# Hybrid recurrent and gated-linear-attention mixer, top-two routed experts, final RMS norm

A Trainium2 kernel in raw Bass, and a series of changes to it. Each change is traced through the code, then its result is given.

The kernel runs four phases: `mixer`, `route`, `experts` and `combine`, each with its own semaphores and one instruction stream per engine. `mixer` loops over four groups of 512 tokens; TensorE fills the four PSUM tensors `big` in turn, Scalar or Vector empties them, and `Steps` counters turn named instructions into semaphore counts that a first build measures and a second build uses. `experts` loops over a run-time number of 128-row blocks: the pool engine gathers rows through `idx`, TensorE multiplies them by staged weights, and the pool engine scatters `ysb` through `place`. `combine` walks 16 tiles through four buffers; each Vector `step` adds one to `dve_steps` and waits for it, and Scalar and the sync queue wait on counts built from `PER`. The program is built twice, and the second build is run.

## The inputs

The reference program's inputs, by name, type and shape:

~~~text
x: float32 [1, 2048, 1024]
norm_mix: float32 [1, 1024]
w_in: float32 [1, 1024, 2576]
conv_w: float32 [1, 4, 512]
conv_b: float32 [1, 512]
w_rg_a: float32 [1, 8, 64, 64]
b_rg_a: float32 [1, 8, 64]
w_rg_x: float32 [1, 8, 64, 64]
b_rg_x: float32 [1, 8, 64]
rg_lambda: float32 [1, 512]
rg_norm: float32 [1, 512]
w_alpha_up: float32 [1, 16, 256]
b_alpha: float32 [1, 256]
gla_norm: float32 [1, 128]
w_out: float32 [1, 1024, 1024]
norm_ffn: float32 [1, 1024]
w_router_group: float32 [1, 1024, 4]
b_router_group: float32 [1, 4]
w_router_expert: float32 [1, 1024, 32]
b_router_expert: float32 [1, 32]
w_exp_gate: float32 [1, 32, 1024, 1024]
w_exp_up: float32 [1, 32, 1024, 1024]
w_exp_down: float32 [1, 32, 1024, 1024]
norm_final: float32 [1024]
~~~

## The kernel

This version passes the check below. Parts that the changes do not touch are left out, as marked.

~~~python
from contextlib import ExitStack
import concourse.bass as bass
from concourse import mybir
F32 = mybir.dt.float32
F32R = mybir.dt.float32r
I32 = mybir.dt.int32
U32 = mybir.dt.uint32
ALU = mybir.AluOpType
ACT = mybir.ActivationFunctionType
AX = mybir.AxisListType.X
P = 128
D = 1024
SEQ = 2048
KT = D // P
RG = 512
CT = RG // P
CONV = 4
HEADS = 4
DK = 64
DV = 128
HP = HEADS * DK // P
RANK = 16
CHUNK = 64
GT = 512
GROUPS = SEQ // GT
TT = GT // P
TILES = SEQ // P
NCH = GT // CHUNK
NG = 4
EPG = 8
NE = NG * EPG
NR = NG + NE
EPS = 1e-6
BLOCKS = (SEQ * 2 + NE * (P - 1) + P - 1) // P
SLOTS = (BLOCKS + 1) * P
GATE_NORM = 16.0
C_RG = 8.0
COL_X, COL_Y, COL_Q, COL_K, COL_V, COL_G, COL_A = 0, 512, 1024, 1280, 1536, 2048, 2560
IN_W = 2576
class Steps:
    def __init__(self, sem, known):
        self.sem, self.known = sem, known
        self.n, self.base, self.per, self.g = 0, 0, None, None
        self.marks = {}
    def begin_loop(self, g):
        self.base, self.n, self.g = self.n, 0, g
        self.ahead, self.marks = self.marks, {}
    def tick(self, name=None):
        self.n += 1
        if name is not None:
            assert name not in self.marks, name
            self.marks[name] = self.n
        return self.sem, 1
    def now(self):
        if self.g is None:
            return self.sem, self.n
        return self.sem, self.base + self.known.get("per", 1) * self.g + self.n
    def at(self, name, g):
        return self.sem, self.known.get("base", 0) + self.known.get("per", 1) * g + self.known.get(name, 1)
    def before(self, name):
        return self.sem, self.known.get("ahead", {}).get(name, 1)
    def table(self):
        return {**self.marks, "base": self.base, "per": self.n, "ahead": self.ahead}
RESULTS = ([(f"T{k}", "AV"[k % 2]) for k in range(KT)]
# ... lines 65 to 75 left out
ORDER = [r for r, _ in RESULTS]
EMPTIED_BY = dict(RESULTS)
def build(nc, T, known):
    tables = {}
    x_rows = T["x"].rearrange("b s d -> (b s) d")
    out_rows = T["out"].rearrange("b s d -> (b s) d")
    w_in = T["w_in"][0].rearrange("(k p) n -> p k n", p=P)
    h_dram = nc.dram_tensor("h_rows", (SEQ, D), F32, kind="Internal").ap()
    hn_dram = nc.dram_tensor("hn_rows", (SEQ, D), F32, kind="Internal").ap()
    slot_dram = nc.dram_tensor("slot_rows", (SLOTS, 2), I32, kind="Internal").ap()
    y_dram = nc.dram_tensor("y_rows", (2 * SEQ + SLOTS, D), F32, kind="Internal").ap()
    with ExitStack() as ctx:
        def keep_sb(name, shape, dt=F32):
            return ctx.enter_context(nc.sbuf_tensor(name, shape, dt))
        def sem(name):
            return ctx.enter_context(nc.semaphore(name))
        ident = keep_sb("ident", [P, P])
        ones = keep_sb("ones", [P, P])
        logits = keep_sb("logits", [P, TILES, NR])
        nffn = keep_sb("nffn", [P, KT])
        mixer(nc, T, known, tables, x_rows, w_in, h_dram, hn_dram, ident, ones, logits, nffn, sem)
        dest = keep_sb("dest", [P, TILES, 2], I32)
        wts = keep_sb("wts", [P, TILES, 2])
        btab = keep_sb("btab", [P, 2 * (BLOCKS + 1) + 1], I32)
        route(nc, slot_dram, ident, ones, logits, dest, wts, btab, sem)
        experts(nc, T, slot_dram, hn_dram, y_dram, ident, nffn, btab, sem)
        combine(nc, T, h_dram, y_dram, out_rows, wts, sem)
    return tables
def mixer(nc, T, known, tables, x_rows, w_in, h_dram, hn_dram, ident, ones, logits, nffn, sem):
    with ExitStack() as ctx:
        def sb(name, shape, dt=F32):
            return ctx.enter_context(nc.sbuf_tensor(name, shape, dt))
        def ps(name, shape, dt=F32):
            return ctx.enter_context(nc.psum_tensor(name, shape, dt))
# ... lines 110 to 175 left out
        S = {k: Steps(sem(f"m_steps_{k}"), known.get(k, {})) for k in "PAV"}
        PE_, A_, V_ = S["P"], S["A"], S["V"]
        def now_in(E, g):
            return E.now()
# ... lines 180 to 183 left out
        N_CONST = 15 + CONV + 4
        @block.sync
        def _(sync):
            def ring_load(i):
                c = tile_cols[i % 12]
                sync.dma_start(ring[:, i % 4], w_in[:, :, c:c + P]).then_inc(wring_in[i % 4], 16)
            def const(dst, src):
                sync.dma_start(dst, src, allow_slow_non_contiguous=True).then_inc(consts_in, 16)
# ... lines 192 to 219 left out
            with sync.Fori(0, GROUPS) as g:
# ... lines 221 to 233 left out
                for t in range(2):
                    sync.wait_ge(h_out[t], 64 * g)
                    sync.dma_start(hres[t], x_rows[bass.ds(g * GT + t * P, P), :]).then_inc(hres_in[t], 16)
                for t in range(TT):
                    sync.wait_ge(*V_.at(f"h{t}", g))
                    sync.dma_start(h_dram[bass.ds(g * GT + t * P, P), :], hres[t % 2]).then_inc(h_out[t % 2], 16)
                    sync.wait_ge(*V_.at(f"hn{t}", g))
                    sync.dma_start(hn_dram[bass.ds(g * GT + t * P, P), :], hn2[t % 2]).then_inc(h_out[t % 2], 16)
                    if t + 2 < TT:
                        sync.wait_ge(h_out[t % 2], 64 * g + 32)
                        sync.dma_start(hres[t % 2], x_rows[bass.ds(g * GT + (t + 2) * P, P), :]).then_inc(hres_in[t % 2], 16)
            for i in range(2):
                sync.wait_ge(h_out[i], 64 * GROUPS)
            sync.wait_ge(x_in, 16 * (GROUPS + 1))
            sync.wait_ge(wvg_in, 16 * (2 * GROUPS + 1))
            for i in range(4):
                sync.wait_ge(wring_in[i], 16 * (3 * GROUPS + 1))
        @block.gpsimd
        def _(pool):
            nc.gpsimd.memset(bd[:], 0.0).then_inc(prep, 1)
            nc.gpsimd.memset(ident[:], 0.0).then_inc(consts_made, 1)
            nc.gpsimd.memset(ones[:], 1.0).then_inc(consts_made, 1)
            nc.gpsimd.memset(attmask, 1.0).then_inc(consts_made, 1)
            nc.gpsimd.memset(restart[:], 1.0).then_inc(consts_made, 1)
            pool.wait_ge(consts_made, 4)
            nc.gpsimd.memset(restart[:].rearrange("p (n c) -> p n c", c=CHUNK)[:, :, 0:1], 0.0).then_inc(consts_made, 1)
            nc.gpsimd.affine_select(out=ident[:], in_=ident[:], compare_op=ALU.not_equal, fill=1.0, base=0,
                                    pattern=[[-1, P]], channel_multiplier=1).then_inc(consts_made, 1)
            am = attmask.rearrange("p (h i) -> p h i", h=HEADS)
            nc.gpsimd.affine_select(out=am, in_=am, compare_op=ALU.is_ge, fill=0.0, base=0,
                                    pattern=[[0, HEADS], [1, P]], channel_multiplier=-1).then_inc(consts_made, 1)
            pool.wait_ge(consts_made, 7)
            nc.gpsimd.memset(am[0:CHUNK, :, CHUNK:P], 0.0).then_inc(consts_made, 1)
            pool.wait_ge(consts_in, 16 * N_CONST)
            pool.wait_ge(wout_in, 16)
            for k in range(KT):
                s = rgn[:, k:k + 1] if k < CT else glan[:]
                nc.gpsimd.tensor_scalar(wout[:, k], wout[:, k], s, None, ALU.mult).then_inc(wout_scaled, 1)
        @block.scalar
        def _(act):
            A = A_
            def own():
                act.wait_ge(*A.now())
            act.wait_ge(consts_in, 16 * N_CONST)
            nc.scalar.activation(sp[:, 0], lam[:], ACT.Abs).then_inc(*A.tick("p0"))
            own()
            nc.scalar.activation(sp[:, 1], sp[:, 0], ACT.Exp, scale=-1.0).then_inc(*A.tick("p1"))
            own()
            nc.scalar.activation(sp[:, 2], sp[:, 1], ACT.Ln, bias=1.0).then_inc(*A.tick("p2"))
# ... lines 283 to 292 left out
            with act.Fori(0, GROUPS) as g:
                A.begin_loop(g)
                def empty(name, dst, **kw):
                    i = ORDER.index(name)
                    func = kw.pop("func", ACT.Copy)
                    act.wait_ge(*PE_.at(name, g))
                    own()
                    nc.scalar.activation(dst, kw.pop("src", big[i % 4][:]), func, **kw).then_inc(*A.tick(kw_name(name)))
                def kw_name(name):
                    return "e:" + name if EMPTIED_BY[name] == "A" else "a:" + name
                for i in range(2):
                    act.wait_ge(h_out[i], 64 * g)
                for k in range(0, KT, 2):
                    empty(f"T{k}", hnT[:, k], scale=nmix[:, k:k + 1])
# ... lines 307 to 313 left out
                own()
                nc.scalar.activation(z1[:], z1[:], ACT.Exp, scale=-1.0).then_inc(*A.tick())
                own()
                nc.scalar.activation(z1[:], z1[:], ACT.Ln, bias=1.0).then_inc(*A.tick("ln"))
                def gates(c):
# ... lines 319 to 322 left out
                    own()
                    nc.scalar.activation(at_, rt, ACT.Exp, scale=sp[:, 0, c:c + 1]).then_inc(*A.tick())
                    nc.scalar.activation(th, rt, ACT.Tanh, scale=sp[:, 3, c:c + 1]).then_inc(*A.tick(f"th{c}"))
                    act.wait_ge(*V_.at(f"oma{c}", g))
                    own()
# ... lines 328 to 330 left out
                own()
                nc.scalar.activation(z1[:], bb[:], ACT.Exp, scale=1.0 / GATE_NORM).then_inc(*A.tick("eb"))
                nc.scalar.activation(z2[:], bb[:], ACT.Exp, scale=-1.0 / GATE_NORM).then_inc(*A.tick("enb"))
                last = bb[:].rearrange("p a (n c) -> p a n c", c=CHUNK)[:, :, :, CHUNK - 1]
                nc.scalar.activation(dc[:], last, ACT.Exp, scale=1.0 / GATE_NORM).then_inc(*A.tick("dc"))
                gates(1)
                act.wait_ge(*V_.at("bend", g))
                own()
                nc.scalar.activation(z1[:], z1[:], ACT.Exp, scale=1.0 / GATE_NORM).then_inc(*A.tick("eend"))
                for c in range(CT):
                    empty(f"Y{c}", yr[:, c], func=ACT.Gelu_apprx_tanh)
# ... lines 342 to 353 left out
                for t in range(TT):
                    act.wait_ge(*PE_.at(f"o{t}", g))
                    nc.scalar.activation(ot[:, t], op[:], ACT.Copy).then_inc(*A.tick(f"o{t}"))
                    own()
                    for h in range(HEADS):
                        j = 32 + t * HEADS + h
                        nc.scalar.activation(junk[:, 0:DV] if h % 2 else junk[:, DV:2 * DV], ot[:, t, h * DV:(h + 1) * DV],
                                             ACT.Square, accum_out=stat[:, j:j + 1]).then_inc(*A.tick(f"os{t}{h}"))
                        own()
                act.wait_ge(*V_.at("oms", g))
                own()
                nc.scalar.activation(stat[:, 64:84], stat[:, 64:84], ACT.Sqrt).then_inc(*A.tick("ort"))
                for t in range(TT):
                    empty(f"YT{t}", qk[:, :, t * P:(t + 1) * P], src=big[ORDER.index(f"YT{t}") % 4][:].rearrange("p (h t) -> p h t", h=HEADS))
                for t in range(TT + 1):
                    if t < TT:
                        act.wait_ge(*V_.at(f"h{t}", g))
                        own()
                        nc.scalar.activation(junk, hres[t % 2], ACT.Square, accum_out=stat[:, 16 + t:17 + t]).then_inc(*A.tick(f"hsq{t}"))
                        act.wait_ge(*V_.at(f"hms{t}", g))
                        own()
                        nc.scalar.activation(stat[:, 20 + t:21 + t], stat[:, 20 + t:21 + t], ACT.Sqrt).then_inc(*A.tick(f"hrt{t}"))
                    if t:
                        i = ORDER.index(f"H{t-1}0")
                        act.wait_ge(*PE_.at(f"H{t-1}0", g))
                        own()
                        for k in range(4):
                            nc.scalar.activation(hn2T[:, k], big[i % 4][:, k * P:(k + 1) * P], ACT.Copy,
                                                 scale=nffn[:, k:k + 1]).then_inc(*A.tick(f"e:H{t-1}0" if k == 3 else None))
                tables["A"] = A.table()
        @block.vector
        def _(dve):
            V = V_
            def own():
                dve.wait_ge(*V.now())
            def op1(name, fn, *a, **k):
                own()
                fn(*a, **k).then_inc(*V.tick(name))
            nc.vector.memset(xr[:, :, 0:CONV - 1], 0.0).then_inc(*V.tick())
            nc.vector.memset(hcar[:], 0.0).then_inc(*V.tick())
            nc.vector.memset(att[:], 0.0).then_inc(*V.tick())
            nc.vector.memset(st[:], 0.0).then_inc(*V.tick("zeroed"))
            dve.wait_ge(consts_made, 8)
            nc.vector.tensor_copy(keepm[:], attmask).then_inc(*V.tick())
            dve.wait_ge(*A_.before("p2"))
            nc.vector.tensor_scalar(sp[:, 1], lam[:], -1.0, 0.0, ALU.mult, ALU.max).then_inc(*V.tick())
            own()
            nc.vector.tensor_tensor(sp[:, 1], sp[:, 1], sp[:, 2], ALU.add).then_inc(*V.tick())
            own()
            nc.vector.tensor_scalar(sp[:, 0], sp[:, 1], -C_RG, None, ALU.mult).then_inc(*V.tick())
            nc.vector.tensor_scalar(sp[:, 3], sp[:, 1], C_RG, None, ALU.mult).then_inc(*V.tick("sp"))
            def norm_rows(n):
                dve.wait_ge(hn_stat, (TT + 1) * n + TT)
                dve.wait_ge(hn_ready, TT * n)
                nc.vector.tensor_scalar(stat[:, 4:8], stat[:, 0:4], 1.0 / D, EPS, ALU.mult, ALU.add).then_inc(hn_rs, 1)
                dve.wait_ge(hn_stat, (TT + 1) * (n + 1))
                nc.vector.reciprocal(stat[:, 12:16], stat[:, 8:12]).then_inc(hn_rs, 1)
                dve.wait_ge(hn_rs, 2 * n + 2)
                for t in range(TT):
                    nc.vector.tensor_scalar(xs[:, t], xs[:, t], stat[:, 12 + t:13 + t], None, ALU.mult).then_inc(hn_ready, 1)
            norm_rows(0)
            with dve.Fori(0, GROUPS) as g:
                V.begin_loop(g)
                def result(name):
                    dve.wait_ge(*PE_.at(name, g))
                    own()
                    return big[ORDER.index(name) % 4]
                for i in range(2):
                    dve.wait_ge(h_out[i], 64 * g)
                for k in range(1, KT, 2):
                    b = result(f"T{k}")
                    nc.vector.tensor_scalar(hnT[:, k], b[:], nmix[:, k:k + 1], None, ALU.mult).then_inc(*V.tick(f"e:T{k}"))
                for c in range(CT):
                    dve.wait_ge(*A_.at(f"e:X{c}", g))
                    own()
                    nc.vector.tensor_scalar(xc[:, c], xr[:, c, 0:GT], cw[:, c, 0:1], cb[:, c:c + 1], ALU.mult, ALU.add).then_inc(*V.tick())
                    for j in range(1, CONV):
                        own()
                        nc.vector.scalar_tensor_tensor(xc[:, c], xr[:, c, j:j + GT], cw[:, c, j:j + 1], xc[:, c],
                                                       ALU.mult, ALU.add).then_inc(*V.tick(f"xc{c}" if j == CONV - 1 else None))
                own()
                nc.vector.tensor_copy(xr[:, :, 0:CONV - 1], xr[:, :, GT:GT + CONV - 1]).then_inc(*V.tick("halo"))
                for c in range(HP):
                    b = result(f"L{c}")
                    dve.wait_ge(*A_.at(f"a:L{c}", g))
                    nc.vector.tensor_scalar(z2[:, c], b[:], bal[:, c:c + 1], 0.0, ALU.add, ALU.min).then_inc(*V.tick(f"e:L{c}"))
# ... lines 440 to 442 left out
                for c in range(HP):
                    own()
                    nc.vector.tensor_tensor_scan(bb[:, c], restart[:], z2[:, c], 0.0, ALU.mult, ALU.add).then_inc(*V.tick("b" if c == HP - 1 else None))
                def rg(c):
                    dve.wait_ge(*A_.at(f"th{c}", g))
# ... lines 448 to 471 left out
                for c in range(HP):
                    bc = bb[:, c].rearrange("p (n c) -> p n c", c=CHUNK)
                    nc.vector.tensor_tensor(z1[:, c].rearrange("p (n c) -> p n c", c=CHUNK),
                                            bc[:, :, CHUNK - 1:CHUNK].to_broadcast([P, NCH, CHUNK]), bc,
                                            ALU.subtract).then_inc(*V.tick("bend" if c else None))
                rg(1)
                dve.wait_ge(*A_.at("eend", g))
# ... lines 479 to 506 left out
                for t in range(TT):
                    for ch in range(2):
# ... lines 509 to 518 left out
                        for c in range(HP):
                            nc.vector.scalar_tensor_tensor(st[:, (j + 1) % 2, c], st[:, j % 2, c], dc[:, c, j:j + 1],
                                                           kvp[:, ch, c], ALU.mult, ALU.add).then_inc(*V.tick(f"st{j+1}" if c else None))
                        if ch == 0 and t + 1 < TT:
                            keep(t + 1)
# ... lines 524 to 531 left out
                for t in range(TT):
                    for h in range(HEADS):
                        cs = slice(h * DV, (h + 1) * DV)
                        j = 64 + t * HEADS + h
                        nc.vector.scalar_tensor_tensor(ot[:, t, cs], ot[:, t, cs], stat[:, j:j + 1], sg[:, t, cs],
                                                       ALU.mult, ALU.mult).then_inc(*V.tick(f"on{t}" if h == HEADS - 1 else None))
                for t in range(TT + 1):
                    if t < TT:
# ... lines 540 to 553 left out
                        if t >= 2:
                            dve.wait_ge(h_out[t % 2], 64 * g + 32)
                            dve.wait_ge(*PE_.at(f"H{t-2}1", g))
                        nc.vector.tensor_scalar(hn2[t % 2], hres[t % 2], stat[:, 24 + t:25 + t], None, ALU.mult).then_inc(*V.tick(f"hn{t}"))
                    if t:
                        b = result(f"H{t-1}1")
                        for k in range(4):
                            nc.vector.tensor_scalar(hn2T[:, 4 + k], b[:, k * P:(k + 1) * P], nffn[:, 4 + k:5 + k], None,
                                                    ALU.mult).then_inc(*V.tick(f"e:H{t-1}1" if k == 3 else None))
                        b = result(f"R{t-1}")
                        if t < TT:
                            nc.vector.tensor_tensor(logits[:, bass.ds(g * TT + t - 1, 1), :], b[:, 0:NR].rearrange("p (a n) -> p a n", a=1),
                                                    rbias[:].rearrange("p (a n) -> p a n", a=1), ALU.add).then_inc(*V.tick(f"e:R{t-1}"))
                        else:
                            nc.vector.tensor_tensor(logits[:, bass.ds(g * TT + t - 1, 1), :], b[:, 0:NR].rearrange("p (a n) -> p a n", a=1),
                                                    rbias[:].rearrange("p (a n) -> p a n", a=1), ALU.add).then_inc(group_done, 1)
                tables["V"] = V.table()
        @block.tensor
        def _(pe):
            pe.wait_ge(consts_made, 8)
            pe.wait_ge(consts_in, 16 * N_CONST)
            with pe.Fori(0, GROUPS) as g:
                PE_.begin_loop(g)
                def bank(name):
                    i = ORDER.index(name)
                    if i >= 4:
                        E = A_ if EMPTIED_BY[ORDER[i - 4]] == "A" else V_
                        pe.wait_ge(*E.at("e:" + ORDER[i - 4], g))
                    return big[i % 4]
                pe.wait_ge(group_done, g)
                pe.wait_ge(hn_ready, TT * (g + 1))
                for k in range(KT):
                    b = bank(f"T{k}")
# ... lines 587 to 598 left out
                def tokens(n, t):
                    b = bank(f"{n}{t}")
                    pe.wait_ge(wvg_in, 32 * g + (16 if n == "V" else 32))
                    for k in range(KT):
                        m = nc.tensor.matmul(b[:], hnT[:, k, t * P:(t + 1) * P], wvg[:, k], start=(k == 0), stop=(k == KT - 1))
                    m.then_inc(*PE_.tick(f"{n}{t}"))
                def gates(c):
                    for i, n in enumerate((f"GA{c}", f"GX{c}")):
                        b = bank(n)
                        pe.wait_ge(*V_.at(f"xc{c}", g))
                        nc.tensor.matmul(b[:], bd[:, i, c], xc[:, c], start=True, stop=True).then_inc(*PE_.tick(n))
# ... lines 610 to 643 left out
                def rows_apart():
                    pe.wait_ge(*PE_.now())
                    pe.sem_inc(passed_p, 1)
# ... lines 647 to 753 left out
def route(nc, slot_dram, ident, ones, logits, dest, wts, btab, sem):
    with ExitStack() as ctx:
        def sb(name, shape, dt=F32):
            return ctx.enter_context(nc.sbuf_tensor(name, shape, dt))
# ... lines 758 to 787 left out
        rk = ctx.enter_context(nc.psum_tensor("rk", [P, TILES * NE], F32))
        tot = ctx.enter_context(nc.psum_tensor("tot", [P, TILES * NE], F32))
# ... lines 790 to 799 left out
        @block.gpsimd
        def _(pool):
            nc.gpsimd.memset(earlier[:], 1.0).then_inc(tables_made, 1)
            nc.gpsimd.iota(no_rows[:, :, 0], [[0, SLOTS // P]], base=0, channel_multiplier=0).then_inc(tables_made, 1)
            nc.gpsimd.iota(no_rows[:, :, 1], [[1, SLOTS // P]], base=2 * SEQ, channel_multiplier=SLOTS // P).then_inc(tables_made, 1)
            nc.gpsimd.iota(gdesc[:], [[-1, NG]], base=NG, channel_multiplier=0,
                           allow_small_or_imprecise_dtypes=True).then_inc(tables_made, 1)
            nc.gpsimd.iota(edesc[:], [[-1, EPG]], base=EPG, channel_multiplier=0,
                           allow_small_or_imprecise_dtypes=True).then_inc(tables_made, 1)
            nc.gpsimd.iota(blk[:], [[1, BLOCKS + 1]], base=0, channel_multiplier=0,
                           allow_small_or_imprecise_dtypes=True).then_inc(tables_made, 1)
            nc.gpsimd.iota(rows[:, :, :, 0], [[P, TILES], [0, 2]], base=0, channel_multiplier=1).then_inc(tables_made, 1)
            nc.gpsimd.iota(rows[:, :, :, 1], [[2 * P, TILES], [1, 2]], base=0, channel_multiplier=2).then_inc(tables_made, 1)
            pool.wait_ge(tables_made, 8)
            nc.gpsimd.affine_select(out=earlier[:], in_=earlier[:], compare_op=ALU.is_gt, fill=0.0, base=0,
                                    pattern=[[1, P]], channel_multiplier=-1).then_inc(tables_made, 1)
            pool.wait_ge(dest_ready, 1)
            pool.wait_ge(slots_zeroed, 16)
            for t in range(TILES):
                for k in range(2):
                    nc.gpsimd.indirect_dma_start(slot_dram, bass.IndirectOffsetOnAxis(dest[:, t, k:k + 1], 0),
                                                 rows[:, t, k], None).then_inc(slots_written, 16)
            pool.wait_ge(slots_written, 16 * 2 * TILES)
        @block.sync
        def _(sync):
            sync.wait_ge(tables_made, 8)
            sync.dma_start(slot_dram.rearrange("(p a) o -> p (a o)", p=P), no_rows[:].rearrange("p a o -> p (a o)")).then_inc(slots_zeroed, 16)
            sync.wait_ge(slots_zeroed, 16)
        @block.scalar
        def _(act):
            act.wait_ge(exp_in, 1)
            nc.scalar.activation(gx[:], gx[:], ACT.Exp).then_inc(exps, 1)
            act.wait_ge(exp_in, 2)
            nc.scalar.activation(mx[:], mx[:], ACT.Exp).then_inc(exps, 1)
        @block.vector
        def _(dve):
            n = [0]
            def step(ins, signal=None):
                if signal is not None:
                    ins.then_inc(signal, 1)
                else:
                    n[0] += 1
                    ins.then_inc(dve_steps, 1)
                    dve.wait_ge(dve_steps, n[0])
            def bc(ap, shape):
                return ap.to_broadcast(shape)
            v = nc.vector
# ... lines 847 to 910 left out
        def _(pe):
            pe.wait_ge(tables_made, 9)
            pe.wait_ge(ohs_ready, 1)
            b = both[:].rearrange("p t e -> p (t e)")
            nc.tensor.matmul(rk[:], earlier[:], b, start=True, stop=True).then_inc(counted, 1)
            nc.tensor.matmul(tot[:], ones[:], b, start=True, stop=True).then_inc(counted, 1)
def experts(nc, T, slot_dram, hn_dram, y_dram, ident, nffn, btab, sem):
    KU = 4
    UNITS = 12
    STAGE = 3
    UW = KU * 512
    with ExitStack() as ctx:
        def sb(name, shape, dt=F32):
            return ctx.enter_context(nc.sbuf_tensor(name, shape, dt))
        def ps(name, shape):
            return ctx.enter_context(nc.psum_tensor(name, shape, F32))
# ... lines 927 to 962 left out
        def unit(u):
            if u < 8:
                n, r = divmod(u, 4)
                return ("gate", "up")[r % 2], n, r // 2
            return "down", None, u - 8
        def unit_rows(u, e):
            kind, n, q = unit(u)
            if kind == "down":
                w = T["w_exp_down"][0].rearrange("e (k p) n -> e p k n", p=P)
                return w[bass.ds(e, 1), :, 2 * q:2 * q + 2, :].rearrange("e p k n -> p (e k) n")
            w = T["w_exp_" + kind][0].rearrange("e (k p) n -> e p k n", p=P)
            return w[bass.ds(e, 1), :, KU * q:KU * q + KU, n * 512:(n + 1) * 512].rearrange("e p k n -> p (e k) n")
        def count_of_blocks(eng):
            return eng.value_load(btab[0:1, 2 * (BLOCKS + 1):], min_val=1, max_val=BLOCKS)
        block = ctx.enter_context(nc.Block())
        @block.sync
        def _(sync):
            n_blocks = count_of_blocks(sync)
            def dst(u):
                kind = unit(u)[0]
                k = 2 if kind == "down" else KU
                return raw[:, u].rearrange("p (k n) -> p k n", k=k)
            first = sync.value_load(btab[0:1, 0:1], min_val=0, max_val=NE - 1)
            for u in range(UNITS):
                sync.dma_start(dst(u), unit_rows(u, first)).then_inc(w_in[u], 16)
            with sync.Fori(0, n_blocks) as b:
                e = sync.value_load(btab[0:1, bass.ds(b + 1, 1)], min_val=0, max_val=NE - 1)
                new = sync.value_load(btab[0:1, bass.ds(b + BLOCKS + 2, 1)], min_val=0, max_val=1)
                srcs = [unit_rows(u, e) for u in range(UNITS)]
                for u in range(UNITS):
                    sync.wait_ge(hi_made, UNITS * b + u + 1)
                    sync.wait_ge(lo_made, UNITS * b + u + 1)
                    sync.dma_start(dst(u), srcs[u], cond=new > 0).then_inc(w_in[u], 16)
            for u in range(UNITS):
                sync.wait_ge(w_in[u], 16 * (n_blocks + 1))
            sync.sem_inc(passed_s, 1)
        @block.gpsimd
        def _(pool):
            n_blocks = count_of_blocks(pool)
            def gather(b):
                nc.gpsimd.dma_start(idx[:], slot_dram[bass.ds(b * P, P), :]).then_inc(idx_in, 16)
                pool.wait_ge(idx_in, 16 * (b + 1))
                pool.sem_inc(passed_g, 1)
                nc.gpsimd.indirect_dma_start(xg[:], None, hn_dram, bass.IndirectOffsetOnAxis(idx[:, 0:1], 0)).then_inc(rows_in, 16)
            gather(0)
            with pool.Fori(0, n_blocks) as b:
                pool.wait_ge(rows_in, 16 * (b + 1))
                pool.wait_ge(y_stored, 16 * b)
                pool.sem_inc(passed_g, 1)
                nc.gpsimd.tensor_copy(place[:], idx[:, 1:2]).then_inc(place_kept, 1)
                pool.wait_ge(place_kept, b + 1)
                pool.wait_ge(x_turned, 2 * (b + 1))
                gather(b + 1)
                pool.wait_ge(y_out_a, b + 1)
                pool.wait_ge(y_out_v, b + 1)
                pool.sem_inc(passed_g, 1)
                nc.gpsimd.indirect_dma_start(y_dram, bass.IndirectOffsetOnAxis(place[:, 0:1], 0), ysb[:], None).then_inc(y_stored, 16)
            pool.wait_ge(rows_in, 16 * (n_blocks + 1))
            pool.wait_ge(y_stored, 16 * n_blocks)
        @block.scalar
        def _(act):
            n_blocks = count_of_blocks(act)
            def split(u, b):
                act.wait_ge(w_in[u], 16 * (b + 1))
                act.wait_ge(stage_free, UNITS * b + u + 1)
                nc.scalar.activation(whi[:, u % STAGE], raw[:, u], ACT.Copy).then_inc(hi_made, 1)
            def x_parts(b):
                for q in range(2):
                    act.wait_ge(x_turned, 2 * b + q + 1)
                    for k in range(4):
                        kk = 4 * q + k
                        nc.scalar.activation(xhi[:, kk], tp[q][:, k * P:(k + 1) * P], ACT.Copy,
                                             scale=nffn[:, kk:kk + 1]).then_inc(x_hi, 1)
            def gelu(n, b):
                act.wait_ge(stage_free, STAGE + UNITS * b + 4 * (n + 1))
                act.wait_ge(h_turned, 2 * b)
                nc.scalar.activation(hb[:, n * 512:(n + 1) * 512], gate[n][:], ACT.Gelu_apprx_tanh).then_inc(gelu_done, 1)
            def h_part(n, b):
                act.wait_ge(h_turned, 2 * b + n + 1)
                nc.scalar.activation(hhi[:, 4 * n:4 * n + 4], tp[n][:].rearrange("p (k t) -> p k t", k=4), ACT.Copy).then_inc(h_hi, 1)
            x_parts(0)
            with act.Fori(0, n_blocks) as b:
                for u in range(8):
                    split(u, b)
                    if u == 5:
                        gelu(0, b)
                split(8, b)
                gelu(1, b)
                h_part(0, b)
                split(9, b)
                h_part(1, b)
                x_parts(b + 1)
                split(10, b)
                split(11, b)
                act.wait_ge(stage_free, STAGE + UNITS * (b + 1))
                act.wait_ge(y_stored, 16 * b)
                nc.scalar.activation(ysb[:, 0:512], yp[0][:], ACT.Copy).then_inc(y_out_a, 1)
        @block.vector
        def _(dve):
            n_blocks = count_of_blocks(dve)
            def split(u, b):
                dve.wait_ge(hi_made, UNITS * b + u + 1)
                nc.vector.tensor_tensor(wlo[:, u % STAGE], raw[:, u], whi[:, u % STAGE].bitcast(F32), ALU.subtract).then_inc(lo_made, 1)
            def x_parts(b):
                for q in range(2):
                    for k in range(4):
                        kk = 4 * q + k
                        dve.wait_ge(x_hi, KT * b + 4 * (q + 1))
                        nc.vector.scalar_tensor_tensor(xlo[:, kk], tp[q][:, k * P:(k + 1) * P], nffn[:, kk:kk + 1],
                                                       xhi[:, kk].bitcast(F32), ALU.mult, ALU.subtract).then_inc(x_lo, 1)
            def h_half(n, b):
                dve.wait_ge(gelu_done, 2 * b + n + 1)
                hs = hb[:, n * 512:(n + 1) * 512]
                nc.vector.tensor_tensor(hs, up[n][:], hs, ALU.mult).then_inc(h_done, 1)
            def h_part(n, b):
                dve.wait_ge(h_hi, 2 * b + n + 1)
                nc.vector.tensor_tensor(hlo[:, 4 * n:4 * n + 4], tp[n][:].rearrange("p (k t) -> p k t", k=4),
                                        hhi[:, 4 * n:4 * n + 4].bitcast(F32), ALU.subtract).then_inc(h_lo, 1)
            x_parts(0)
            with dve.Fori(0, n_blocks) as b:
                for u in range(8):
                    split(u, b)
                    if u == 5:
                        h_half(0, b)
                split(8, b)
                h_half(1, b)
                h_part(0, b)
                split(9, b)
                h_part(1, b)
                x_parts(b + 1)
                split(10, b)
                split(11, b)
                dve.wait_ge(stage_free, STAGE + UNITS * (b + 1))
                dve.wait_ge(y_stored, 16 * b)
                nc.vector.tensor_copy(ysb[:, 512:D], yp[1][:]).then_inc(y_out_v, 1)
        @block.tensor
        def _(pe):
            n_blocks = count_of_blocks(pe)
            def turn_x(b):
                pe.wait_ge(rows_in, 16 * (b + 1))
                for q in range(2):
                    if q == 0:
                        pe.wait_ge(h_lo, 2 * b)
                    for k in range(4):
                        kk = 4 * q + k
                        m = nc.tensor.transpose(tp[q][:, k * P:(k + 1) * P], xg[:, kk * P:(kk + 1) * P], ident[:])
                    m.then_inc(x_turned, 1)
            def turn_h(n, b):
                pe.wait_ge(h_done, 2 * b + n + 1)
                pe.wait_ge(x_lo, KT * (b + 1))
                for k in range(4):
                    m = nc.tensor.transpose(tp[n][:, k * P:(k + 1) * P], hb[:, (4 * n + k) * P:(4 * n + k + 1) * P], ident[:])
                m.then_inc(h_turned, 1)
            def three(out, ahi, alo, u, col, first, last):
                s = slice(col * 512, (col + 1) * 512)
                nc.tensor.matmul(out, ahi, whi[:, u % STAGE, s], start=first, stop=False)
                nc.tensor.matmul(out, ahi, wlo[:, u % STAGE, s], start=False, stop=False)
                return nc.tensor.matmul(out, alo, whi[:, u % STAGE, s], start=False, stop=last)
            def run_unit(u, b):
                kind, n, q = unit(u)
                pe.wait_ge(lo_made, UNITS * b + u + 1)
                if kind == "down":
                    if u == 8:
                        pe.wait_ge(y_out_a, b)
                        pe.wait_ge(y_out_v, b)
                    for k in range(2):
                        kk = 2 * q + k
                        for nn in range(2):
                            m = three(yp[nn][:], hhi[:, kk], hlo[:, kk], u, 2 * k + nn, kk == 0, kk == KT - 1)
                else:
                    out = (gate if kind == "gate" else up)[n]
                    for k in range(KU):
                        kk = KU * q + k
                        m = three(out[:], xhi[:, kk], xlo[:, kk], u, k, kk == 0, kk == KT - 1)
                return m
            pe.sem_inc(stage_free, STAGE)
            turn_x(0)
            with pe.Fori(0, n_blocks) as b:
                pe.wait_ge(x_lo, KT * (b + 1))
                for u in range(UNITS):
                    if u == 8:
                        turn_h(0, b)
                        pe.wait_ge(h_lo, 2 * b + 1)
                    if u == 10:
                        pe.wait_ge(h_lo, 2 * b + 2)
                    m = run_unit(u, b)
                    m.then_inc(stage_free, 1)
                    if u == 8:
                        turn_h(1, b)
                    if u == 9:
                        turn_x(b + 1)
def combine(nc, T, h_dram, y_dram, out_rows, wts, sem):
    BUF = 4
    with ExitStack() as ctx:
        def sb(name, shape, dt=F32):
            return ctx.enter_context(nc.sbuf_tensor(name, shape, dt))
        h = sb("c_h", [P, BUF, D])
        y = sb("c_y", [P, BUF, 2, D])
        o = sb("c_o", [P, BUF, D])
        nf = sb("c_nf", [P, D])
        stt = sb("c_st", [P, 4 * TILES])
        nf_in = sem("c_nf_in")
        h_in = [sem(f"c_h_in{i}") for i in range(BUF)]
        y_in = [sem(f"c_y_in{i}") for i in range(BUF)]
        out_st = [sem(f"c_out{i}") for i in range(BUF)]
        dve_steps = sem("c_dve_steps")
        sq_done = sem("c_sq_done")
        rt_done = sem("c_rt_done")
        PER = 5
        block = ctx.enter_context(nc.Block())
        @block.sync
        def _(sync):
            sync.dma_start(nf[:], T["norm_final"].rearrange("(a d) -> a d", a=1).partition_broadcast(P)).then_inc(nf_in, 16)
            for t in range(TILES):
                if t >= BUF:
                    sync.wait_ge(dve_steps, PER * (t - BUF + 1))
                sync.dma_start(h[:, t % BUF], h_dram[t * P:(t + 1) * P, :]).then_inc(h_in[t % BUF], 16)
                sync.dma_start(y[:, t % BUF], y_dram[2 * t * P:2 * (t + 1) * P, :].rearrange("(p k) d -> p k d", k=2)).then_inc(y_in[t % BUF], 16)
        @block.scalar
        def _(act):
            for t in range(TILES):
                i = t % BUF
                act.wait_ge(dve_steps, PER * t + 2)
                nc.scalar.activation(y[:, i, 0], h[:, i], ACT.Square, accum_out=stt[:, t:t + 1]).then_inc(sq_done, 1)
                act.wait_ge(dve_steps, PER * t + 3)
                nc.scalar.activation(stt[:, 2 * TILES + t:2 * TILES + t + 1], stt[:, TILES + t:TILES + t + 1], ACT.Sqrt).then_inc(rt_done, 1)
                act.wait_ge(dve_steps, PER * t + PER)
                act.dma_start(out_rows[t * P:(t + 1) * P, :], o[:, i]).then_inc(out_st[i], 16)
            for i in range(BUF):
                act.wait_ge(out_st[i], 16 * (TILES // BUF))
        @block.vector
        def _(dve):
            dve.wait_ge(nf_in, 16)
            n = 0
            def step(ins):
                nonlocal n
                n += 1
                ins.then_inc(dve_steps, 1)
                dve.wait_ge(dve_steps, n)
            for t in range(TILES):
                i = t % BUF
                c = lambda q: stt[:, q * TILES + t:q * TILES + t + 1]
                dve.wait_ge(h_in[i], 16 * (t // BUF + 1))
                dve.wait_ge(y_in[i], 16 * (t // BUF + 1))
                for k in range(2):
                    step(nc.vector.scalar_tensor_tensor(h[:, i], y[:, i, k], wts[:, t, k:k + 1], h[:, i], ALU.mult, ALU.add))
                dve.wait_ge(sq_done, t + 1)
                step(nc.vector.tensor_scalar(c(1), c(0), 1.0 / D, EPS, ALU.mult, ALU.add))
                dve.wait_ge(rt_done, t + 1)
                step(nc.vector.reciprocal(c(3), c(2)))
                if t >= BUF:
                    dve.wait_ge(out_st[i], 16 * (t // BUF))
                step(nc.vector.scalar_tensor_tensor(o[:, i], h[:, i], c(3), nf[:], ALU.mult, ALU.mult))
_INS = ["x", "norm_mix", "w_in", "conv_w", "conv_b", "w_rg_a", "b_rg_a", "w_rg_x", "b_rg_x", "rg_lambda",
        "rg_norm", "w_alpha_up", "b_alpha", "gla_norm", "w_out", "norm_ffn", "w_router_group",
        "b_router_group", "w_router_expert", "b_router_expert", "w_exp_gate", "w_exp_up", "w_exp_down",
        "norm_final"]
def kernel(**inputs):
    import numpy as np
    import concourse.bacc as bacc
    from concourse.bass_utils import run_bass_kernel_spmd
    arrays = {n: np.ascontiguousarray(inputs[n]) for n in _INS}
    known = {}
    for _ in range(2):
        nc = bacc.Bacc("TRN2", target_bir_lowering=False, num_devices=1)
        T = {n: nc.dram_tensor(f"in_{n}", a.shape, mybir.dt.from_np(a.dtype), kind="ExternalInput").ap()
             for n, a in arrays.items()}
        T["out"] = nc.dram_tensor("out_0", (1, SEQ, D), F32, kind="ExternalOutput").ap()
        known = build(nc, T, known)
    r = run_bass_kernel_spmd(nc, [{f"in_{n}": a for n, a in arrays.items()}], core_ids=[0])
    return r.results[0]["out_0"]
~~~

## The check

Each version is built for the chip and then run in the instruction-level simulator with its race detector on. The run must end, and the outputs must be finite and agree with the reference within bounds. A version can fail by a data race (a PSUM bank conflict among them), a semaphore race, a deadlock, NaN or inf, wrong values, a read of memory that it has not written, or a refusal by the build. The simulator fills memory that was never written with NaN and refuses most reads of bytes that still belong to an earlier tile.

## Change 1, to the kernel above

~~~diff
--- before.py
+++ after.py
@@ -1,4 +1,5 @@
 from contextlib import ExitStack
+import numpy as np
 import concourse.bass as bass
 from concourse import mybir
 F32 = mybir.dt.float32
@@ -1008,7 +1009,6 @@
             with pool.Fori(0, n_blocks) as b:
                 pool.wait_ge(rows_in, 16 * (b + 1))
                 pool.wait_ge(y_stored, 16 * b)
-                pool.sem_inc(passed_g, 1)
                 nc.gpsimd.tensor_copy(place[:], idx[:, 1:2]).then_inc(place_kept, 1)
                 pool.wait_ge(place_kept, b + 1)
                 pool.wait_ge(x_turned, 2 * (b + 1))
@@ -1168,7 +1168,7 @@
         dve_steps = sem("c_dve_steps")
         sq_done = sem("c_sq_done")
         rt_done = sem("c_rt_done")
-        PER = 5
+        PER = 6
         block = ctx.enter_context(nc.Block())
         @block.sync
         def _(sync):
@@ -1212,7 +1212,8 @@
                 step(nc.vector.reciprocal(c(3), c(2)))
                 if t >= BUF:
                     dve.wait_ge(out_st[i], 16 * (t // BUF))
-                step(nc.vector.scalar_tensor_tensor(o[:, i], h[:, i], c(3), nf[:], ALU.mult, ALU.mult))
+                step(nc.vector.memset(stt[:, 0:0 + 1], 0.0) if False else nc.vector.tensor_scalar(c(1), c(3), 1.0, None, ALU.mult))
+                step(nc.vector.scalar_tensor_tensor(o[:, i], h[:, i], c(1), nf[:], ALU.mult, ALU.mult))
 _INS = ["x", "norm_mix", "w_in", "conv_w", "conv_b", "w_rg_a", "b_rg_a", "w_rg_x", "b_rg_x", "rg_lambda",
         "rg_norm", "w_alpha_up", "b_alpha", "gla_norm", "w_out", "norm_ffn", "w_router_group",
         "b_router_group", "w_router_expert", "b_router_expert", "w_exp_gate", "w_exp_up", "w_exp_down",
~~~

The change imports numpy at module level, drops one `passed_g` increment in the `experts` pool loop, and adds a `combine` step through `c(1)` with `PER` set to 6. Two things are to be checked: whether each wait on `dve_steps` names the step whose result it needs, and whether the copy into `place` stays ordered after the gather and the earlier scatter without that increment.

The tile body in `combine` makes six `step` calls, and `PER` is 6. Counts 6t + 1 and 6t + 2 update `h`, 6t + 3 writes `c(1)`, 6t + 4 writes `c(3)`, 6t + 5 copies it to `c(1)`, 6t + 6 writes `o`. Scalar waits for 6t + 2 before `Square`, 6t + 3 before `Sqrt` and 6t + 6 before its output DMA; sync waits for 6(t - 3), the end of tile t - 4, before reusing that buffer. Every wait names its producer. The copy into `c(1)` comes after the wait for `rt_done`, so `Sqrt` has already read the old value.

In the pool loop, `idx` was loaded under `idx_in` inside `gather`, and `rows_in` at 16(b + 1) says gather b has landed. `y_stored` at 16b says all b earlier scatters, the readers of `place`, are complete. Both waits still precede the copy. The five engine blocks of `experts` contain no wait on `passed_g`, so no count comes up short.

The module-level import only binds `np` a second time.

Verdict: it passes the check.

Result: the version passed the check.

## Change 2, on top of change 1

This one passes the check and is taken as given; later changes start from it.

~~~diff
--- before.py
+++ after.py
@@ -1009,6 +1009,7 @@
             with pool.Fori(0, n_blocks) as b:
                 pool.wait_ge(rows_in, 16 * (b + 1))
                 pool.wait_ge(y_stored, 16 * b)
+                pool.sem_inc(passed_g, 1)
                 nc.gpsimd.tensor_copy(place[:], idx[:, 1:2]).then_inc(place_kept, 1)
                 pool.wait_ge(place_kept, b + 1)
                 pool.wait_ge(x_turned, 2 * (b + 1))
@@ -1218,17 +1219,17 @@
         "rg_norm", "w_alpha_up", "b_alpha", "gla_norm", "w_out", "norm_ffn", "w_router_group",
         "b_router_group", "w_router_expert", "b_router_expert", "w_exp_gate", "w_exp_up", "w_exp_down",
         "norm_final"]
+def _program(arrays, known):
+    import concourse.bacc as bacc
+    nc = bacc.Bacc("TRN2", target_bir_lowering=False, num_devices=1)
+    T = {n: nc.dram_tensor(f"in_{n}", a.shape, mybir.dt.from_np(a.dtype), kind="ExternalInput").ap()
+         for n, a in arrays.items()}
+    T["out"] = nc.dram_tensor("out_0", (1, SEQ, D), F32, kind="ExternalOutput").ap()
+    return nc, build(nc, T, known)
 def kernel(**inputs):
-    import numpy as np
-    import concourse.bacc as bacc
     from concourse.bass_utils import run_bass_kernel_spmd
     arrays = {n: np.ascontiguousarray(inputs[n]) for n in _INS}
-    known = {}
-    for _ in range(2):
-        nc = bacc.Bacc("TRN2", target_bir_lowering=False, num_devices=1)
-        T = {n: nc.dram_tensor(f"in_{n}", a.shape, mybir.dt.from_np(a.dtype), kind="ExternalInput").ap()
-             for n, a in arrays.items()}
-        T["out"] = nc.dram_tensor("out_0", (1, SEQ, D), F32, kind="ExternalOutput").ap()
-        known = build(nc, T, known)
+    _, known = _program(arrays, {})
+    nc, _ = _program(arrays, known)
     r = run_bass_kernel_spmd(nc, [{f"in_{n}": a for n, a in arrays.items()}], core_ids=[0])
     return r.results[0]["out_0"]
~~~

## Change 3, on top of change 2

~~~diff
--- before.py
+++ after.py
@@ -1169,7 +1169,7 @@
         dve_steps = sem("c_dve_steps")
         sq_done = sem("c_sq_done")
         rt_done = sem("c_rt_done")
-        PER = 6
+        PER = 5
         block = ctx.enter_context(nc.Block())
         @block.sync
         def _(sync):
@@ -1213,8 +1213,7 @@
                 step(nc.vector.reciprocal(c(3), c(2)))
                 if t >= BUF:
                     dve.wait_ge(out_st[i], 16 * (t // BUF))
-                step(nc.vector.memset(stt[:, 0:0 + 1], 0.0) if False else nc.vector.tensor_scalar(c(1), c(3), 1.0, None, ALU.mult))
-                step(nc.vector.scalar_tensor_tensor(o[:, i], h[:, i], c(1), nf[:], ALU.mult, ALU.mult))
+                step(nc.vector.scalar_tensor_tensor(o[:, i], h[:, i], c(3), nf[:], ALU.mult, ALU.mult))
 _INS = ["x", "norm_mix", "w_in", "conv_w", "conv_b", "w_rg_a", "b_rg_a", "w_rg_x", "b_rg_x", "rg_lambda",
         "rg_norm", "w_alpha_up", "b_alpha", "gla_norm", "w_out", "norm_ffn", "w_router_group",
         "b_router_group", "w_router_expert", "b_router_expert", "w_exp_gate", "w_exp_up", "w_exp_down",
~~~

The change removes the `combine` step that copied `c(3)` into `c(1)`, lets the final step read `c(3)` directly, and sets `PER` to 5. Two things are to be checked: whether the number of `step` calls per tile equals `PER` for every wait on `dve_steps`, and whether `c(3)` holds the finished reciprocal when the step writing `o` reads it.

After the change a tile makes five `step` calls: two updates of `h`, the scaled mean in `c(1)`, the reciprocal in `c(3)`, and `o`. With `PER` at 5 these are counts 5t + 1 to 5t + 5. Scalar waits for 5t + 2 before `Square`, which is the second update of `h`; for 5t + 3 before `Sqrt`, which is the write of `c(1)`; and for 5t + 5 before the output DMA, which is the write of `o`. Sync waits for 5(t - 3), the last step of tile t - 4, whose buffers it refills. Over 16 tiles the count reaches 80, and Scalar's last wait is for 5 · 15 + 5 = 80.

`c(3)` is written at count 5t + 4 by `reciprocal`, which follows `dve.wait_ge(rt_done, t + 1)` and so reads a finished `Sqrt`. `step` then executes `dve.wait_ge(dve_steps, n)` before the final instruction is issued, and that count is raised on completion. The step writing `o` therefore reads a completed `c(3)`, and `c(3)` has a single writer per tile.

Verdict: it passes the check.

Result: the version passed the check.

## Change 4, on top of change 2

~~~diff
--- before.py
+++ after.py
@@ -1009,7 +1009,6 @@
             with pool.Fori(0, n_blocks) as b:
                 pool.wait_ge(rows_in, 16 * (b + 1))
                 pool.wait_ge(y_stored, 16 * b)
-                pool.sem_inc(passed_g, 1)
                 nc.gpsimd.tensor_copy(place[:], idx[:, 1:2]).then_inc(place_kept, 1)
                 pool.wait_ge(place_kept, b + 1)
                 pool.wait_ge(x_turned, 2 * (b + 1))
@@ -1169,7 +1168,7 @@
         dve_steps = sem("c_dve_steps")
         sq_done = sem("c_sq_done")
         rt_done = sem("c_rt_done")
-        PER = 6
+        PER = 5
         block = ctx.enter_context(nc.Block())
         @block.sync
         def _(sync):
~~~

The change removes the `passed_g` increment at the head of the `experts` pool loop and sets `PER` to 5 in `combine`, leaving its steps as they are. Two things are to be checked: whether the copy into `place` stays ordered after the gather and the earlier scatter without that increment, and whether every wait on `dve_steps` built from `PER` names the step whose result it needs.

The copy into `place` follows `pool.wait_ge(rows_in, 16 * (b + 1))` and `pool.wait_ge(y_stored, 16 * b)`. The second is met only when all b earlier scatters, the readers of `place`, have added their 16, and `idx` was already waited for through `idx_in`. No engine block of `experts` waits on `passed_g`, so the first place holds.

In `combine` the version it starts from makes six `step` calls per tile, and they remain. Tile t's first write of `c(1)` is count 6t + 3, while Scalar's wait before `Sqrt` becomes 5t + 3. Tile 0 agrees at 3. For tile 1 the wait is 8, the second update of `h`, and `c(1)` is step 9, held behind `sq_done` 2. `Sqrt` goes ahead after `Square` and count 8, reading a column of `stt` that `combine` has not yet written.

Tile 0's output DMA also leaves one step early, at 5 when `o` is step 6. Step 6 begins on that same count while the DMA is being set up, so there a write is already under way; `Sqrt` is released no later than step 9, so nothing orders the write of its column before its read.

Verdict: it reads memory that it has not written, or goes out of bounds.

Result: the version read memory that it had not written, or went out of bounds.

~~~text
RuntimeError: Attempt to read data for sbuf tensor c_st (id: 99) accessed memory that's potentially conflicting with
  - raw (line 925, 
~~~
